# A change to a kernel

A Trainium2 kernel in Tile. Each change is traced through the code before it is run; then its result is given, and at the end why.

## The inputs

From the reference program:

~~~python
D_MODEL = 2048
BATCH = 1
SEQ = 512
DEPTH = 1
HEAD_DIM = 128
N_HEADS_A = 8
N_HEADS_B = 8
D_A = N_HEADS_A * HEAD_DIM
D_B = N_HEADS_B * HEAD_DIM
D_MIX = D_A + D_B
Q_RANK = 512
IDX_HEADS = 16
IDX_DIM = 64
TOPK_MAX = 256
N_BUCKETS = 32
MAX_DISTANCE = 128
Q_BLOCK = 128
N_GROUPS = 4
EXPERTS_PER_GROUP = 8
N_EXPERTS = N_GROUPS * EXPERTS_PER_GROUP
EXPERT_TOPK = 2
D_EXPERT = 512
MOE_BLOCK = 128
N_MOD = 6
EPS = 1e-6
IN_COLS = (Q_RANK, HEAD_DIM, HEAD_DIM, IDX_DIM, IDX_HEADS, D_B, D_B, D_B)
D_IN = sum(IN_COLS)
kernel_name = "hymba_dsa_stickbreak_hmoe_layer"
_drawn_inputs = setup_inputs
def setup_inputs(seed: int = 0) -> dict:
    key = jax.random.key(seed)
    ks = jax.random.split(key, 24)
    f = jnp.float32
    nrm = lambda k, shape, s: jax.random.normal(k, shape, f) * s
    L, D = DEPTH, D_MODEL
    return {
        "x": nrm(ks[0], (BATCH, SEQ, D), 1.0),
        "c": nrm(ks[1], (BATCH, D), 1.0),
        "w_mod": nrm(ks[2], (L, D, N_MOD * D), 0.5 * D ** -0.5),
        "b_mod": nrm(ks[3], (L, N_MOD * D), 0.02),
        "ln1_g": 1.0 + nrm(ks[4], (L, D), 0.02),
        "w_in": nrm(ks[5], (L, D, D_IN), D ** -0.5),
        "q_norm_g": 1.0 + nrm(ks[6], (L, Q_RANK), 0.02),
        "w_q_up": nrm(ks[7], (L, Q_RANK, D_A + IDX_HEADS * IDX_DIM), Q_RANK ** -0.5),
        "q_gain": 1.0 + nrm(ks[8], (L, HEAD_DIM), 0.02),
        "k_gain": 1.0 + nrm(ks[9], (L, HEAD_DIM), 0.02),
        "rel_bias": nrm(ks[10], (N_BUCKETS, N_HEADS_A), 0.5),
        "gn_a": 1.0 + nrm(ks[11], (L, D_A), 0.02),
        "gn_b": 1.0 + nrm(ks[12], (L, D_B), 0.02),
        "w_out": nrm(ks[13], (L, D_MIX, D), D_MIX ** -0.5),
        "ln2_g": 1.0 + nrm(ks[14], (L, D), 0.02),
        "router_g": nrm(ks[15], (L, D, N_GROUPS), D ** -0.5),
        "router_e": nrm(ks[16], (L, D, N_EXPERTS), D ** -0.5),
        "w_gate": nrm(ks[17], (L, N_EXPERTS, D, D_EXPERT), D ** -0.5),
        "w_up": nrm(ks[18], (L, N_EXPERTS, D, D_EXPERT), D ** -0.5),
        "w_down": nrm(ks[19], (L, N_EXPERTS, D_EXPERT, D), D_EXPERT ** -0.5),
    }
def setup_inputs(seed=0):
    import zlib
    import numpy as np
    out = dict(_drawn_inputs(seed))
    spreads = {}
    factors = {'ln1_g': 4.006,
     'q_norm_g': 4.74,
     'q_gain': 8.0,
     'k_gain': 8.0,
     'gn_a': 8.0,
     'gn_b': 7.873,
     'ln2_g': 4.507}
    for name, (base, spread) in spreads.items():
        noise = np.random.default_rng([zlib.crc32(name.encode()), seed]).standard_normal(out[name].shape)
        drawn = base * np.exp(spread * noise) if base else spread * noise
        out[name] = __import__('jax').numpy.asarray(drawn.astype(out[name].dtype))
    for name, factor in factors.items():
        out[name] = (out[name] * factor).astype(out[name].dtype)
    return out
~~~

## The kernel

This version passes the check below. Parts that the changes do not touch are left out, as marked.

~~~python
import math
from contextlib import ExitStack
import numpy as np
import concourse.bass as bass
import concourse.tile as tile
from concourse import mybir
from concourse.bass import ds
from concourse._compat import with_exitstack
F32 = mybir.dt.float32
F32R = mybir.dt.float32r
BF = mybir.dt.bfloat16
I32 = mybir.dt.int32
AF = mybir.ActivationFunctionType
OP = mybir.AluOpType
AX = mybir.AxisListType
PSUM = bass.MemoryType.PSUM
P = 128
S = 512
D = 2048
HD = 128
NA = 848
NE = 32
EPS = 1e-6
NEG = -1e30
SEL = -3e38
CAP = 64
V_SC1, V_SH1, V_SC2, V_SH2, V_LN1, V_LN2, V_C = (16 * i for i in range(7))
V_QN, V_QG, V_KG, V_GA, V_GB = 112, 116, 117, 118, 126
NV = 134
C_ID, C_US, C_CM, C_SK, C_EI, C_D8, C_D4, C_K, C_T = 0, 128, 256, 384, 400, 432, 440, 444, 508
NC_ = 516
AWAY = 4096
ORDER = ("B0", "B4", "Q2", "Q3", "Q0", "Q1", "B1", "B3", "B5")
SEGS = ("B0 B4 Q2 Q3", "Q0 Q1 B1", "B3", "B5", "O0 O1", "O2 O3 O4 O5")
MODS = (20, 2, 6, 12, 4, 17)
RATES = (1.2, 1.4, 1.1, 1.5, 0.6, 0.95, 0.2, 0.8, 0.65)
ROOM = (3, 3, 4)
PRE = 3
FAR = ("B0",)
class Lanes:
    def __init__(self, n):
        self.q, self.owed, self.k = [[] for _ in range(n)], 0.0, 0
    def add(self, lane, *gs):
        self.q[lane] += gs
    def tick(self, n=1.0):
        self.owed += n * len(self.q)
        while self.owed >= 1:
            self.owed -= 1
            q = self.q[self.k]
            self.k = (self.k + 1) % len(self.q)
            if q and next(q[0], StopIteration) is StopIteration:
                q.pop(0)
    def until(self, cond):
        while not cond():
            self.tick()
    def drain(self):
        self.until(lambda: not any(self.q))
@with_exitstack
def tile_hybrid_layer(ctx: ExitStack, tc, A, out, dbg=None):
    nc = tc.nc
    xT, w_mod, rel_bias = (A[k] for k in ("xT", "w_mod", "rel_bias"))
    w_gate, w_up, w_down = A["w_gate"], A["w_up"], A["w_down"]
    sm = ctx.enter_context(tc.tile_pool(name="sm", bufs=1))
    big = ctx.enter_context(tc.tile_pool(name="big", bufs=23))
    ps = ctx.enter_context(tc.tile_pool(name="ps", bufs=4, space=PSUM))
    ctx.enter_context(tc.manual_schedule())
    def slot(shape, dt=F32, name="b"):
        t = big.tile(shape, dt, name=name, tag="b")
        return t
    def bank(tag, name, dt=F32):
        t = ps.tile([P, 512], dt, name=name, tag=tag)
        return t
    V, G, T, SC, Q = nc.vector, nc.gpsimd, nc.tensor, nc.scalar, nc.sync
    def act(o, i, f=AF.Copy, **kw):
        return SC.activation(o, i, f, **kw)
    def mm(o, l, r, start, stop, skip=False):
        return T.matmul(o, l, r, start=start, stop=stop, skip_group_check=skip)
    def debug(name, ap):
        if dbg is not None and name in dbg:
            G.dma_start(dbg[name], ap)
    def k2(shape, name, dt=F32):
        t = sm.tile(shape, dt, name=name, tag="k2", bufs=4)
        return t
    vecs = sm.tile([P, NV], F32, name="vecs")
    cst = sm.tile([P, NC_], F32, name="cst")
    ohd = k2([32, 384], "ohd")
    relb = sm.tile([32, 8], F32, name="relb")
    Q.dma_start(vecs, A["vecs"])
    xt = []
    def load_x(c):
        t = slot([P, 4, S], name=f"xt{c}")
        for e in range(2):
            Q.dma_start(t[:, 2 * e:2 * e + 2], xT.rearrange("(c e p j) t -> c e p j t", c=4, e=2, j=2)[c, e])
        xt.append(t)
    G.dma_start(cst, A["cst"])
    G.dma_start(ohd, A["ohd"])
    G.dma_start(relb, rel_bias)
    ident = cst[:, C_ID:C_ID + 128]
    one1 = sm.tile([P, 1], F32, name="one1")
    V.memset(one1, 1.0)
    mone1 = sm.tile([P, 1], F32, name="mone1")
    V.memset(mone1, -1.0)
    ones, mones = (t.to_broadcast([P, P]) for t in (one1, mone1))
    eps = sm.tile([P, 1], F32, name="eps")
    V.memset(eps, EPS)
    negU = sm.tile([P, P], F32, name="negU")
    cmask = cst[:, C_CM:C_CM + 128]
    ustrict = cst[:, C_US:C_US + 128]
    identb = sm.tile([P, P], BF, name="identb")
    smaskb = sm.tile([P, P], BF, name="smaskb")
    nc.scalar.preload_act_table_set("natural_log_exp_and_others")
    sil = sm.tile([P, 16], F32, name="sil")
    act(sil, vecs[:, V_C:V_C + 16], AF.Exp, scale=-1.0)
    V.tensor_scalar(sil, sil, 1.0, None, op0=OP.add)
    V.reciprocal(sil, sil)
    V.tensor_tensor(sil, sil, vecs[:, V_C:V_C + 16], op=OP.mult)
    def rstd(o, i, n):
        act(o, i, AF.Ln, scale=1.0 / n, bias=eps)
        act(o, o, AF.Exp, scale=-0.5)
        t = sm.tile(list(o.shape), F32, name="rt", tag="tmp", bufs=3)
        V.scalar_tensor_tensor(t, i, n * EPS, o, op0=OP.add, op1=OP.mult)
        V.scalar_tensor_tensor(t, t, 1.0 / n, o, op0=OP.mult, op1=OP.mult)
        V.tensor_scalar(t, t, -0.5, 1.5, op0=OP.mult, op1=OP.add)
        V.tensor_tensor(o, o, t, op=OP.mult)
    w_mod_v = w_mod.rearrange("(p i) n -> p i n", i=16)
    w_g_v = w_gate.rearrange("e (c p j) f -> e c p j f", c=4, j=4)
    w_u_v = w_up.rearrange("e (c p j) f -> e c p j f", c=4, j=4)
    w_d_v = w_down.rearrange("e (j p) d -> e j p d", p=P)
    w_dc_v = w_down.rearrange("e (j p) d -> e p j d", p=P)
    SH1, SC1, G1, SH2, SC2, G2 = range(6)
    def src(it):
        k = it[0]
        if k == "m":
            _, v, c, q = it
            if c is None:
                return w_mod_v[:, q, v * D:v * D + D], [P, D]
            o, n, r = PIECES[c]
            return A["w_m1"][c, v, q].rearrange("p (r n) -> p r n", r=r), [P, r, n]
        if k == "A":
            _, c, h = it
            return A["w_a"][c, h].rearrange("p (j n) -> p j n", j=2), [P, 2, NA]
        if k == "B":
            _, n, c = it
            return A["w_b"][n, c].rearrange("e p (j n) -> p e j n", j=2), [P, 2, 2, 512]
        if k == "Q":
            return A["w_q"][it[1]].rearrange("p (j n) -> p j n", j=4), [P, 4, 512]
        if k == "O":
            _, c, q = it
            return A["w_o"][c, q].rearrange("p (j n) -> p j n", j=4), [P, 4, 512]
        if k == "g":
            return w_g_v[it[1], it[2]], [P, 4, 512]
        if k == "u":
            return w_u_v[it[1], it[2]], [P, 4, 512]
        if it[1] >= NE - 2:
            return w_dc_v[it[1]][..., 512 * it[2]:512 * it[2] + 512], [P, 4, 512]
        return w_d_v[it[1], it[2]], [P, D]
    PIECES = tuple((256 * d, 256, 8) for d in range(8))
    items = []
    def halves(w):
        return [w] if w[0] == "A" else [w + (0,), w + (1,)]
    for d, (o, n, r) in enumerate(PIECES):
        mod = [("m", v, d, q) for v in (SH1, SC1) for q in range(16 // r)]
        es = [(o // 512, o % 512 // 256 + e) for e in range(n // 256)]
        wa, wb = ([k + e for e in es] for k in (("A",), ("B", 2)))
        k = len(mod) // 2
        items += mod[:k] + wa + mod[k:] + wb
    later = [("m", v, None, q) for v in (SC2, G1, SH2, G2) for q in range(16)]
    early, later = later[:PRE], later[PRE:]
    items += early
    def spread(ws, n):
        ws = [p for w in ws for p in halves(w)]
        for k, w in enumerate(ws):
            items.append(w)
            for _ in range(n * (k + 1) // len(ws) - n * k // len(ws)):
                items.append(later.pop(0))
    work = {n: [("B", int(n[1]), c) for c in range(4)] if n[0] == "B" else [("Q", int(n[1]))] for n in ORDER}
    OSEG = ((0, 0, 2), (1, 0, 2), (0, 2, 4), (1, 2, 4), (2, 0, 4), (3, 0, 4))
    work.update({f"O{k}": [("O", c, q) for q in range(a, b)] for k, (c, a, b) in enumerate(OSEG)})
    seg = [sum((work[n] for n in names.split()), []) for names in SEGS]
    for ws, n in zip(seg, MODS):
        spread(ws, n)
    n_phase1 = len(items)
    for n in range(NE // 2):
        items += [(k, 2 * n + r, c) for k in "gud" for c in range(4) for r in range(2)]
    raw, begun, n_loaded = {}, set(), 0
    def load_to(n):
        nonlocal n_loaded
        while n_loaded < min(n, len(items)):
            it = items[n_loaded]
            n_loaded += 1
            if it[0] in "BQO":
                it = it[:-1]
                if it in begun:
                    continue
                begun.add(it)
            ap, shape = src(it)
            t = slot(shape, name="w_" + "_".join(map(str, it)))
            if it[0] == "B":
                for e in range(2):
                    Q.dma_start(t[:, e], ap[:, e])
            else:
                Q.dma_start(t, ap)
            raw[it] = t
    deferred = []
    def later_run():
        for d in deferred:
            d[0] -= 1
        while deferred and deferred[0][0] <= 0:
            deferred.pop(0)[1]()
    modc = sm.tile([P, 64], F32, name="modc")
    a1, sh1, a2, sh2 = (modc[:, 16 * i:16 * i + 16] for i in range(4))
    accs, rowv = {}, {}
    def gemv(acc, w, s, first):
        if first:
            V.tensor_scalar(acc, w, s, None, op0=OP.mult)
        else:
            V.scalar_tensor_tensor(acc, w, s, acc, op0=OP.mult, op1=OP.add)
    def mod_chunk(v, c, q, lag):
        w = raw.pop(("m", v, c, q))
        if c is None:
            if q == 0:
                accs[v] = slot([P, D], name=f"accv{v}")
                if v in (G1, G2):
                    G.memset(accs[v], 0.0)
                    G.dma_start(accs[v][0:1], A["b_gate"][int(v == G2):int(v == G2) + 1])
            gemv(accs[v], w, sil[:, q:q + 1], q == 0 and v not in (G1, G2))
            if q == 15:
                for b in range(4):
                    deferred.append([lag + b // 2, lambda b=b: mod_done(v, b, accs[v][:, 512 * b:512 * b + 512])])
            return
        o, n, r = PIECES[c]
        if q == 0:
            accs[v, c] = k2([P, n], f"acc{v}{c}") if v == SH1 and c else bank("at", f"md{v}{c}")
        acc = accs[v, c]
        for i in range(r):
            s = sil[:, r * q + i:r * q + i + 1]
            if v == SC1 or c == 0:
                k = 32 * (i % 4)
                mm(acc[k:k + 32, :n], s.to_broadcast([P, 32]), w[:, i], q == 0 and i < 4, r * q + i >= 12, True)
            else:
                gemv(acc, w[:, i], s, q == 0 and i == 0)
    def first_cols(c):
        o, n, _ = PIECES[c]
        return n // 256, slice(o // 128, (o + n) // 128)
    def turned(v, c):
        pb = accs.pop((v, c))
        e, k = first_cols(c)
        row = sm.tile([P, 256 * e], F32, name="row", tag="tmp", bufs=3)
        act(row, pb[:, :256 * e])
        yield
        for m in range(e):
            for j in range(2):
                T.transpose(pb[:, 256 * m + 128 * j:256 * m + 128 * j + 128],
                            row[:, 256 * m:256 * m + 256].rearrange("r (p j) -> r j p", j=2)[:, j], ident)
        dst, bo = ((sh1, V_SH1), (a1, V_SC1))[v == SC1]
        V.tensor_reduce(dst[:, k], pb[:, :256 * e].rearrange("p (j i r) -> p j r i", i=4, r=32)[:, :, 0], axis=AX.X, op=OP.add)
        V.tensor_tensor(dst[:, k], dst[:, k], vecs[:, bo + k.start:bo + k.stop], op=OP.add)
        if v == SC1:
            V.scalar_tensor_tensor(a1[:, k], a1[:, k], 1.0, vecs[:, V_LN1 + k.start:V_LN1 + k.stop],
                                   op0=OP.add, op1=OP.mult)
    def sh1_done(c):
        pb, acc = bank("at", f"sh1{c}"), accs.pop((SH1, c))
        e, k = first_cols(c)
        l = acc.rearrange("p (m q j) -> p m j q", m=e, j=2)
        for m in range(e):
            for j in range(2):
                for q in range(4):
                    qs = slice(32 * q, 32 * q + 32)
                    mm(pb[qs, 2 * m + j:2 * m + j + 1], l[:, m, j, qs], one1, True, True)
        V.tensor_tensor(sh1[:, k], pb[:, :2 * e], vecs[:, V_SH1 + k.start:V_SH1 + k.stop], op=OP.add)
    def mod_done(v, c, acc):
        pb = bank("at", f"md{v}{c}")
        if v in (G1, G2):
            mm(pb, ones, acc, True, True)
            act(acc, pb)
            rowv[v] = accs[v]
            return
        l = acc.rearrange("p (q j) -> p j q", j=4)
        for j in range(4):
            for q in range(4):
                qs = slice(32 * q, 32 * q + 32)
                mm(pb[qs, j:j + 1], l[:, j, qs], one1, True, True)
        cs = slice(4 * c, 4 * c + 4)
        bo, dst = {SC2: (V_SC2, a2), SH2: (V_SH2, sh2)}[v]
        V.tensor_tensor(dst[:, cs], pb[:, :4], vecs[:, bo + 4 * c:bo + 4 * c + 4], op=OP.add)
        if v == SC2:
# ... lines 287 to 289 left out
    def split(src_t, shape, name):
        h, l = slot(shape, F32R, name=name + "H"), slot(shape, F32R, name=name + "L")
        act(h, src_t)
        V.tensor_tensor(l, src_t, h.bitcast(F32), op=OP.subtract)
        return h, l
    def make_h(c, j):
        if j == 0:
            hH.append(slot([P, 4, S], F32R, name=f"h{c}H"))
            hL.append(slot([P, 4, S], F32R, name=f"h{c}L"))
        k = 4 * c + j
        t, h = xt[c][:, j], hH[c][:, j]
        act(t, t, AF.Identity, scale=a1[:, k:k + 1], bias=sh1[:, k:k + 1])
        act(h, t)
        V.tensor_tensor(hL[c][:, j], t, h.bitcast(F32), op=OP.subtract)
        if j == 3:
            debug(f"hH{c}", hH[c].bitcast(F32))
            debug(f"hL{c}", hL[c].bitcast(F32))
    HL, low_eng = {}, [V]
    def w_chunk(it):
        if it[0] == "A":
            HL[it] = split(raw.pop(it), [P, 2, NA], "wa")
            return
        h = it[-1]
        w = raw.pop(it[:-1]) if h else raw[it[:-1]]
        t = slot([P, 2, 2, 512], F32R, name="hl")
        s = w[:, h] if it[0] == "B" else w[:, 2 * h:2 * h + 2]
        act(t[:, 0], s)
        low_eng[0].tensor_tensor(t[:, 1], s, t[:, 0].bitcast(F32), op=OP.subtract)
        HL[it] = (t[:, 0], t[:, 1])
    AHEAD, LAG = 3, 2
    n_done = 0
    def advance(it, lag):
        nonlocal n_done
        target = it if isinstance(it, int) else items.index(it)
        while n_done <= target:
            load_to(n_done + 1 + AHEAD)
            cur = items[n_done]
            n_done += 1
            if cur[0] == "m":
                mod_chunk(*cur[1:], lag)
            else:
                w_chunk(cur)
        load_to(n_done + AHEAD)
    V.tensor_copy(identb, ident)
    V.tensor_scalar(smaskb, ustrict, -NEG, NEG, op0=OP.mult, op1=OP.add)
    V.tensor_scalar(negU, ustrict, -1.0, None, op0=OP.add)
    pb = bank("at", "b31")
    mm(pb[:8, :384], relb, ohd, True, True)
    brow = k2([8, 384], "brow")
    b31 = sm.tile([8, 1], F32, name="b31")
    V.tensor_copy(b31, pb[:8, 0:1])
    V.tensor_scalar(brow, pb[:8, :384], b31, None, op0=OP.subtract)
    dram = ctx.enter_context(tc.tile_pool(name="dram", bufs=1, space=bass.MemoryType.DRAM))
    bd = dram.tile([8, 384], F32, name="bd")
    G.dma_start(bd, brow)
    rb = sm.tile([P, S], F32, name="rb", tag="rb", bufs=2)
# ... lines 346 to 348 left out
    AHEAD = 6
    load_to(6)
    for c in range(4):
        sq = slot([P, 4, S], name=f"xsq{c}")
        act(sq, xt[c], AF.Square)
        sr = sm.tile([P, S], F32, name="sqr", tag="tmp", bufs=3)
        V.tensor_tensor(sq[:, 0:2], sq[:, 0:2], sq[:, 2:4], op=OP.add)
        V.tensor_tensor(sr, sq[:, 0], sq[:, 1], op=OP.add)
        mm(pss, ones, sr, c == 0, c == 3)
    rstd(rb, pss, D)
    def times_rb(c, js, eng):
        for j in js:
            eng.tensor_tensor(xt[c][:, j], xt[c][:, j], rb, op=OP.mult)
    times_rb(0, range(2), V)
    tb = []
    def make_tb():
        hank = slot([P, 8, 256], name="hank")
        G.dma_start(hank, bass.AP(tensor=bd.tensor, offset=bd.offset, ap=[[1, P], [384, 8], [1, 256]]))
# ... lines 367 to 382 left out
    def three(o, l, r, first, last):
        mm(o, l[0], r[0], first, False, True)
        mm(o, l[0], r[1], False, False, True)
        mm(o, l[1], r[0], False, last, True)
    def add_to(o, pb, first):
        if first:
            act(o, pb)
        else:
            V.tensor_tensor(o, o, pb, op=OP.add)
    def piece(d):
        o, n, _ = PIECES[d]
        c = o // 512
        es = range(o % 512 // 256, (o % 512 + n) // 256)
        js = [2 * e + j for e in es for j in range(2)]
        A, B = ({e: HL.pop(k + (e,)) for e in es} for k in (("A", c), ("B", 2, c)))
        first, last = d == 0, d == len(PIECES) - 1
        def w(W, j, cs):
            return [t[:, j % 2, cs] for t in W[j // 2]]
        def h(j, ts=slice(0, S)):
            return hH[c][:, j, ts], hL[c][:, j, ts]
        for j in js:
            for n in range(4):
                three(cq_ps[n], w(A, j, slice(128 * n, 128 * n + 128)), h(j), first and j == 0, last and j == 3)
# ... lines 406 to 410 left out
        pb = bank("at", "ka")
        for j in js:
            three(pb, w(A, j, slice(512, 640)), h(j), j == js[0], j == js[-1])
        add_to(kp, pb, first)
        yield
        for i in range(2):
            pb = bank("at", "nat")
            for t in range(2):
                for j in js:
                    three(pb[:, 208 * t:208 * t + 208], h(j, slice(256 * i + 128 * t, 256 * i + 128 * t + 128)),
                          w(A, j, slice(640, 848)), j == js[0] and t == 0, j == js[-1])
            add_to(nat[:, 2 * i:2 * i + 2], pb[:, :416].rearrange("p (t n) -> p t n", t=2), first)
            yield
        for i in range(4):
            pb = bank("at", "B2")
            for j in js:
                three(pb, w(B, j, slice(128 * i, 128 * i + 128)), h(j), j == js[0], j == js[-1])
            add_to(kb[0][:, i], pb, first)
            yield
# ... lines 430 to 456 left out
    def first_main():
        for it in early:
            advance(it, 0)
            yield
        yield from range(3 - PRE)
        for h in range(2):
            advance((ORDER[0][0], int(ORDER[0][1]), 0, h), 0)
            yield
# ... lines 465 to 476 left out
    AHEAD = 3
    ksq = sm.tile([P, S], F32, name="ksq", tag="tmp", bufs=3)
    act(ksq, kp, AF.Square)
    cqH, cqL = [], []
    def chain_a():
# ... lines 482 to 489 left out
        kd = sm.tile([P, 4, 2, 64], F32, name="kd", tag="tmp", bufs=3)
# ... lines 491 to 493 left out
        rc = sm.tile([P, S], F32, name="rc", tag="rb", bufs=2)
        rk = sm.tile([P, S], F32, name="rk", tag="rb", bufs=2)
# ... lines 496 to 498 left out
        for n in range(4):
            V.scalar_tensor_tensor(cq[:, n], cq[:, n], vecs[:, V_QN + n:V_QN + n + 1], rc,
                                   op0=OP.mult, op1=OP.mult)
            act(h[:, n], cq[:, n])
            V.tensor_tensor(l[:, n], cq[:, n], h[:, n].bitcast(F32), op=OP.subtract)
            yield
        cqH.append(h)
        cqL.append(l)
        debug("cq", cq)
        kq = sm.tile([P, 1], F32, name="kq")
        V.tensor_tensor(kq, vecs[:, V_KG:V_KG + 1], vecs[:, V_QG:V_QG + 1], op=OP.mult)
        V.tensor_scalar(kq, kq, HD ** -0.5, None, op0=OP.mult)
        V.scalar_tensor_tensor(kp, kp, kq, rk, op0=OP.mult, op1=OP.mult)
# ... lines 512 to 514 left out
        act(absw, nat[:, :, 192:208], AF.Abs, scale=1.0 / 32)
        act(sgnw, nat[:, :, 192:208], AF.Sign)
        yield
        act(kidx, pt)
        debug("kp", kp)
        debug("kidx", kidx)
        yield
    qa, qi = [None, None], [None, None]
    rq = sm.tile([P, 2, 4, 4], F32, name="rq")
    qb_done, kb_done, vb_done = [False, False], [True, False], [False, False]
    mbanks = {}
    def main_b(n, c, h):
        wH, wL = HL.pop(("B", n, c, h))
        if c == 0 and h == 0:
            mbanks["b"] = [bank("mm", f"B{n}{i}") for i in range(4)]
        pm = mbanks["b"]
        for i in range(4):
            for jj in range(2):
                j = 2 * h + jj
                first, last = c == 0 and j == 0, c == 3 and j == 3
                a, b = hH[c][:, j], hL[c][:, j]
                s = slice(128 * i, 128 * i + 128)
                if n < 4:
                    mm(pm[i], wH[:, jj, s], a, first, False)
                    mm(pm[i], wH[:, jj, s], b, False, False)
                    mm(pm[i], wL[:, jj, s], a, False, last)
                else:
                    mm(pm[i], a[:, s], wH[:, jj], first, False)
                    mm(pm[i], a[:, s], wL[:, jj], False, False)
                    mm(pm[i], b[:, s], wH[:, jj], False, last)
            if c == 3 and h == 1:
                lst = (qb, kb, vb)[n // 2]
                if i == 0:
                    lst[n % 2] = slot([P, 4, S], name=f"B{n}")
                act(lst[n % 2][:, i], pm[i], scale=HD ** -0.5 if n < 2 else 1.0)
                if i == 3:
                    (qb_done, kb_done, vb_done)[n // 2][n % 2] = True
                    debug(f"B{n}", lst[n % 2])
            yield
        if n == 5 and h == 1:
            h_left[0] -= 1
    def main_q(n, h):
        wH, wL = HL.pop(("Q", n, h))
        if h == 0:
            mbanks["b"] = [bank("mm", f"Q{n}{i}") for i in range(4)]
        pm = mbanks["b"]
        for i in range(4):
            for jj in range(2):
                j = 2 * h + jj
                a, b = cqH[0][:, j], cqL[0][:, j]
                s = slice(128 * i, 128 * i + 128)
                mm(pm[i], wH[:, jj, s], a, j == 0, False)
                mm(pm[i], wH[:, jj, s], b, False, False)
                mm(pm[i], wL[:, jj, s], a, False, j == 3)
            if h == 1:
                lst = qi if n >= 2 else qa
                if i == 0:
                    lst[n % 2] = slot([P, 4, S], name=f"Q{n}")
                act(lst[n % 2][:, i], pm[i])
            yield
        if h == 1 and n < 2:
            lanes.add(2, q_norm(n))
    def q_norm(n):
        pq = bank("at", "qss")
        for i in range(4):
            sq = sm.tile([P, S], F32, name="qsq", tag="tmp", bufs=3)
            act(sq, qa[n][:, i], AF.Square)
            yield
            for tt in range(4):
                mm(pq[:, 4 * i + tt:4 * i + tt + 1], sq[:, 128 * tt:128 * tt + 128], one1, True, True)
        rstd(rq[:, n], pq[:, :16].rearrange("p (i t) -> p i t", i=4), HD)
        yield
        rq_done[n] = True
    rq_done = [False, False]
    sel = [None] * 4
    indexed, selected = [None, False, False, False], [True, False, False, False]
    def index(i):
        W = 128 * (i + 1)
        sel[i] = acc = k2([P, W], f"sel{i}")
        G.memset(acc[:, :W - 128], 0.0)
        G.tensor_copy(acc[:, W - 128:], cmask)
        for h2 in range(0, 16, 2):
            pbs = [bank("at", f"ix{k}") for k in range(2)]
            for k, pb in enumerate(pbs):
                r = slice(64 * k, 64 * k + 64)
                mm(pb[:, :W], qi[h2 // 8][r, (h2 // 2) % 4, 128 * i:128 * i + 128], kidx[r, :W], True, True)
            yield
            for k, pb in enumerate(pbs):
                rt = sm.tile([P, S], F32, name="rt", tag="tmp", bufs=3)
                act(rt[:, :W], pb[:, :W], AF.Relu, scale=absw[:, i, h2 + k:h2 + k + 1])
                V.scalar_tensor_tensor(acc, rt[:, :W], sgnw[:, i, h2 + k:h2 + k + 1], acc, op0=OP.mult, op1=OP.add)
                if k == 0:
                    yield
        debug(f"score{i}", acc)
        indexed[i] = True
        yield
    def topk(i):
        while not indexed[i]:
            yield
        W = 128 * (i + 1)
        acc = sel[i]
        for r in range(16):
            m8 = sm.tile([P, 8], F32, name="m8", tag="m8", bufs=2)
            V.max(out=m8, in_=acc)
            V.match_replace(out=acc, in_to_replace=m8, in_values=acc, imm_value=SEL)
            yield
        V.tensor_scalar(acc, acc, SEL, NEG, op0=OP.not_equal, op1=OP.mult)
        selected[i] = True
        yield
    def dsa(i, hp):
        W = 128 * (i + 1)
        ts = slice(128 * i, 128 * i + 128)
        g, h0 = hp // 2, 2 * (hp % 2)
        while not (selected[i] and rq_done[g] and tb):
            yield
        both = slot([P, 2, 2, S], name="lg")
        lg, pT = both[:, 0], both[:, 1].rearrange("p a b -> p (a b)").rearrange("p (b n) -> p b n", b=4)
        nm = sm.tile([P, 6], F32, name="nm", tag="nm", bufs=2)
        mk = cmask if i == 0 else sel[i]
        for hh in range(2):
            pb = bank("at", "lgp")
            mm(pb[:, :W], qa[g][:, h0 + hh, ts], kp[:, :W], True, True)
            yield
            V.scalar_tensor_tensor(lg[:, hh, :W], pb[:, :W], rq[:, g, h0 + hh, i:i + 1], mk,
                                   op0=OP.mult, op1=OP.add)
        if i == 0:
            V.tensor_tensor(lg[:, :, :W], lg[:, :, :W], tb[0][:, 2 * hp:2 * hp + 2, 128:], op=OP.add)
        else:
            V.tensor_tensor(lg[:, :, W - 256:W], lg[:, :, W - 256:W], tb[0][:, 2 * hp:2 * hp + 2, :], op=OP.add)
        V.reduce_max(out=nm[:, 0:2], in_=lg[:, :, :W], axis=AX.X, negate=True)
        yield
        for hh in range(2):
            act(lg[:, hh, :W], lg[:, hh, :W], AF.Exp, bias=nm[:, hh:hh + 1], accum_out=nm[:, 2 + hh:3 + hh])
        yield
        V.reciprocal(nm[:, 4:6], nm[:, 2:4])
        for hh in range(2):
            act(lg[:, hh, :W], lg[:, hh, :W], AF.Identity, scale=nm[:, 4 + hh:5 + hh])
        yield
        for b in range(0, i + 1, 2):
            n = min(2, i + 1 - b)
            pb = bank("at", "pTp")
            for k in range(n):
                for hh in range(2):
                    T.transpose(pb[:, 256 * k + 128 * hh:256 * k + 128 * hh + 128],
                                lg[:, hh, 128 * (b + k):128 * (b + k) + 128], ident)
            yield
            act(pT[:, b:b + n], pb[:, :256 * n].rearrange("p (k n) -> p k n", k=n))
        yield
        po = bank("at", "po")
        for b in range(i + 1):
            mm(po[:, :256], nat[:, b, 0:128], pT[:, b], b == 0, b == i)
        yield
        act(qa[g][:, h0:h0 + 2, ts], po[:, :256].rearrange("p (h t) -> p h t", h=2))
        dsa_left[0] -= 1
    dsa_left = [16]
    ssb = [None, None]
    pk = [slice(o, o + 512 - 128 * j) for j, o in enumerate((0, 512, 896, 1152))]
    todo, weighed = list(range(8)), []
    def stick(h):
        g, hh = divmod(h, 4)
        q, k = qb[g], kb[g]
        opened[0] += 1
        buf = slot([P, 1664], name="st")
        tot = buf[:, 1152:1664]
        for js in ((2, 3), (1,), (0,)):
            o = pk[js[0]].start
            at = {j: slice(pk[j].start - o, pk[j].stop - o) for j in js}
            n = at[js[-1]].stop
            z = bank("at", "z")[:, :n]
            for j in js:
                zj = z[:, at[j]]
                mm(zj, k[:, hh, 128 * j:128 * j + 128], q[:, hh, 128 * j:], j == js[0], False, True)
                mm(zj[:, 0:128], identb, smaskb, False, False, True)
            yield
            e = buf[:, o:o + n]
            act(e, z, AF.Abs)
            act(e, e, AF.Exp, scale=-1.0)
            act(e, e, AF.Ln, bias=one1)
            yield
            V.scalar_tensor_tensor(e, z, 0.0, e, op0=OP.max, op1=OP.add)
            yield
            if js == (2, 3):
                mm(z[:, 128:256], mones, e[:, 256:384], False, False, True)
                G.tensor_tensor(tot[:, 384:], e[:, 128:256], e[:, 256:384], op=OP.add)
            else:
                mm(z[:, 128:], mones, tot[:, 128 * js[0] + 128:], False, False, True)
            for j in js:
                mm(z[:, at[j]], negU, e[:, at[j]], False, j == js[-1], True)
            if js == (1,):
                G.tensor_tensor(tot[:, 256:], tot[:, 256:], e[:, 128:], op=OP.add)
            if js[0]:
                G.tensor_copy(tot[:, 128 * js[0]:128 * js[0] + 128], e[:, 0:128])
            yield
            act(e, z, AF.Exp)
            yield
        weighed.append((h, buf))
    def stick_pv(h, buf):
        g, hh = divmod(h, 4)
        po = bank("at", "pob")
        for j in (3, 2, 1, 0):
            mm(po[:, 128 * j:], vb[g][:, j, 128 * hh:128 * hh + 128], buf[:, pk[j]], j == 3, j == 0, True)
        yield
        act(qb[g][:, hh], po)
        if ssb[g] is None:
            ssb[g] = k2([P, S], f"ssb{g}")
            act(ssb[g], po, AF.Square)
        else:
            t = sm.tile([P, S], F32, name="sqt", tag="tmp", bufs=3)
            act(t, po, AF.Square)
            G.tensor_tensor(ssb[g], ssb[g], t, op=OP.add)
        stick_left[0] -= 1
        opened[0] -= 1
        yield
    opened = [0]
    def room():
        return ROOM[0] if len(todo) > 4 else ROOM[1] if dsa_left[0] else ROOM[2] if h_left[0] > 2 else 5
    def sticks(left=0):
        while stick_left[0] > left:
            if weighed and vb_done[weighed[0][0] // 4]:
                yield from stick_pv(*weighed.pop(0))
            elif len(todo) > left and opened[0] < room() and kb_done[todo[0] // 4] and qb_done[todo[0] // 4]:
                yield from stick(todo.pop(0))
            else:
                yield
    stick_left = [8]
    oS = {}
    def norm_o(n, o, gn):
        while (dsa_left, stick_left)[n][0]:
            yield
        if n == 0:
            ss = [k2([P, S], "ssa")]
            act(ss[0], o[0][:, 0], AF.Square)
            for h in range(1, 8):
                sq = sm.tile([P, S], F32, name="osq", tag="tmp", bufs=3)
                act(sq, o[h // 4][:, h % 4], AF.Square)
                G.tensor_tensor(ss[0], ss[0], sq, op=OP.add)
                yield
        else:
            ss = ssb[:1]
            V.tensor_tensor(ss[0], ssb[0], ssb[1], op=OP.add)
        yield
        pb = bank("at", f"on{n}")
        for g, sq in enumerate(ss):
            mm(pb, ones, sq, g == 0, g == len(ss) - 1)
        r = sm.tile([P, S], F32, name=f"ro{n}", tag="rb", bufs=2)
        yield
        rstd(r, pb, 1024)
        yield
        for g in range(2):
            while not h_left[0] <= 2:
                yield
            h, l = (slot([P, 4, S], F32R, name=f"o{n}{g}{z}") for z in "HL")
            for hh in range(5):
                if hh < 4:
                    k = gn + 4 * g + hh
                    V.scalar_tensor_tensor(o[g][:, hh], o[g][:, hh], vecs[:, k:k + 1], r, op0=OP.mult, op1=OP.mult)
                    act(h[:, hh], o[g][:, hh])
                if hh:
                    i = hh - 1
                    V.tensor_tensor(l[:, i], o[g][:, i], h[:, i].bitcast(F32), op=OP.subtract)
                    if i % 2:
                        yield
            oS[n, g] = h, l
            debug(f"o{n}{g}", o[g])
    h_left = [4]
    lanes = Lanes(4)
    main = []
    for n in ORDER:
        main += [(n[0], int(n[1])) + (c, h) if n[0] == "B" else (n[0], int(n[1]), h)
                 for c in range(4 if n[0] == "B" else 1) for h in range(2)]
    def steps(name, rate):
        for it in (it for it in main if it[0] + str(it[1]) == name):
            advance(it, LAG)
            nx = main.index(it) + (2 if name in FAR else 1)
            if nx < len(main):
                advance(main[nx], LAG)
            for _ in (main_b if it[0] == "B" else main_q)(*it[1:]):
                lanes.tick(rate)
            later_run()
    lanes.add(0, chain_a())
    lanes.add(1, make_tb())
    steps("B0", 0.5)
    lanes.drain()
    lanes.add(2, sticks(4))
    lanes.add(3, sticks(4))
    steps("B4", RATES[0])
    steps("Q2", RATES[0])
    steps("Q3", RATES[0])
    low_eng[0] = G
    lanes.add(0, index(1), index(2), index(3), sticks())
    lanes.add(1, topk(1), topk(2), topk(3), norm_o(0, qa, V_GA))
    steps("Q0", RATES[1])
    steps("Q1", RATES[1])
    lanes.add(2, *(dsa(i, hp) for i in range(4) for hp in (0, 2)), sticks())
    lanes.add(3, *(dsa(i, hp) for i in range(4) for hp in (1, 3)), sticks(), norm_o(1, qb, V_GB))
    steps("B1", RATES[2])
    steps("B3", RATES[3])
    low_eng[0] = V
    steps("B5", RATES[4])
    lanes.until(lambda: (0, 1) in oS)
    out_v = out.rearrange("(t p) d -> p t d", p=P)
    x1 = []
    ssx = sm.tile([P, 4, 4], F32, name="ssx")
    Rs = slot([P, 2, 16, 36], name="router")
    R0, R3 = Rs[:, 0], Rs[:, 1]
    G.dma_start(R0, A["router"].rearrange("p (j n) -> p j n", j=16))
    rowb = sm.tile([P, 36], F32, name="rowb")
    rt = [None]
    oneb = sm.tile([P, 1], BF, name="oneb")
    tokv = sm.tile([P, 4, 5], BF, name="tokv")
    def router_b():
        V.tensor_copy(identb, ustrict)
        V.tensor_copy(oneb, one1)
        V.tensor_copy(tokv[:, :, 0:2].rearrange("p t n -> p n t"),
                      cst[:, C_T:C_T + 8].rearrange("p (n t) -> p n t", n=2))
        pb = bank("at", "rowb")
        for j in range(16):
            mm(pb[:, :36], sh2[:, j:j + 1].to_broadcast([P, P]), R0[:, j], j == 0, j == 15)
        V.tensor_copy(rowb, pb[:, :36])
    def router_w():
        V.tensor_tensor(R3, R0, a2[:, :, None].to_broadcast([P, 16, 36]), op=OP.mult)
        rt[0] = bank("at", "router")
    def main_o(c, q, h, start, stop):
        wH, wL = HL.pop(("O", c, q, h))
        if start:
            mbanks["b"] = [bank("mm", f"O{c}{i}") for i in range(4)]
        if q == 0 and h == 0:
            xc = slot([P, 4, 512], name=f"x1_{c}")
            Q.dma_start(xc, A["x"][c].rearrange("p (t d) -> p t d", t=4))
            x1.append(xc)
        pm = mbanks["b"]
        oH, oL = oS[q // 2, q % 2]
        for t in range(4):
            ts = slice(128 * t, 128 * t + 128)
            for jj in range(2):
                j = 2 * h + jj
                first, last = start and jj == 0, stop and jj == 1
                mm(pm[t], oH[:, j, ts], wH[:, jj], first, False)
                mm(pm[t], oH[:, j, ts], wL[:, jj], False, False)
                mm(pm[t], oL[:, j, ts], wH[:, jj], False, last)
            if (c, q, h) == (3, 3, 1):
                add_up(c, t, pm)
                keep(c, t)
                if t:
                    turn(c, t - 1)
                if t > 1:
                    route(c, t - 2)
            yield
        if stop:
            if c == 3:
                turn(c, 3)
                route(c, 2)
                route(c, 3)
                V.tensor_reduce(rs, ssx, axis=AX.X, op=OP.add)
                rstd(r2, rs, D)
            while len(deferred) > (2 if c == 3 else 0):
                later_run()
            if c < 3:
                for t in range(4):
                    add_up(c, t, pm)
                if q == 3:
                    keep(c)
                    lanes.add(0, resid(c))
    r2, rs = (sm.tile([P, 4], F32, name=n) for n in ("r2", "rs"))
    x1T = {}
    def add_up(c, t, pm):
        tmp = sm.tile([P, S], F32, name="mix", tag="tmp", bufs=3)
        V.tensor_tensor(tmp, pm[t], rowv[G1][:, 512 * c:512 * c + 512], op=OP.mult)
        V.tensor_tensor(x1[c][:, t], x1[c][:, t], tmp, op=OP.add)
    x1d = dram.tile([S, D], F32, name="x1d")
    def keep(c, t=None):
        ts = slice(0, 4) if t is None else slice(t, t + 1)
        G.dma_start(x1d.rearrange("(t p) d -> p t d", p=P)[:, ts, 512 * c:512 * c + 512], x1[c][:, ts])
    def turn(c, t):
        pt = bank("at", "x1t")
        for j in range(4):
            T.transpose(pt[:, 128 * j:128 * j + 128], x1[c][:, t].rearrange("p (k j) -> p j k", j=4)[:, j], ident)
        x1T[t] = sm.tile([P, S], F32, name="x1T", tag="rb", bufs=2)
        jk = sm.tile([P, S], F32, name="jk", tag="tmp", bufs=3)
        if (c, t) == (3, 3):
            act(jk, x1[c][:, t], AF.Square, accum_out=ssx[:, t, c:c + 1])
            act(x1T[t], pt)
        else:
            act(x1T[t], pt)
            act(jk, x1[c][:, t], AF.Square, accum_out=ssx[:, t, c:c + 1])
    def route(c, t):
        for j in range(4):
            mm(rt[0][:, 36 * t:36 * t + 36], x1T[t][:, 128 * j:128 * j + 128], R3[:, 4 * c + j],
               c == 0 and t == 0 and j == 0, c == 3 and t == 3 and j == 3, True)
    def resid(c):
        if c == 0:
            router_w()
        if c == 2:
            router_b()
        for t in range(5):
            if t < 4:
                turn(c, t)
            if t:
                route(c, t - 1)
            yield
        debug(f"x1_{c}", x1[c])
# ... lines 916 to 934 left out
    def st(shape, name):
        return sm.tile(shape, F32, name=name)
# ... lines 937 to 943 left out
    def part(shape):
        n, o = math.prod(shape[1:]), used[0]
        used[0] += n
        v = scratch[:, o:o + n]
        return v if len(shape) == 2 else v.rearrange("p (a b) -> p a b", a=shape[1])
    def bc(v, n):
        return v[:, :, None].to_broadcast([P, 4, n])
    def exps(o, i, m, n, name):
        z = part([P, 4])
        V.tensor_tensor(o, i, bc(m, n), op=OP.subtract)
        act(o, o, AF.Exp)
        V.tensor_reduce(z, o, axis=AX.X, op=OP.add)
        V.reciprocal(z, z)
        return z
    def first_max(oh, m, i, order, n, name):
        V.reduce_max(out=m, in_=i, axis=AX.X)
        V.tensor_tensor(oh, i, bc(m, n), op=OP.is_equal)
        V.tensor_tensor(oh, oh, order[:, None, :].to_broadcast([P, 4, n]), op=OP.mult)
        w = part([P, 4])
        V.reduce_max(out=w, in_=oh, axis=AX.X)
        V.tensor_tensor(oh, oh, bc(w, n), op=OP.is_equal)
# ... lines 965 to 968 left out
    tmp = sm.tile([P, 4, 4, 8], F32, name="lsel", tag="tmp", bufs=3)
    V.tensor_tensor(tmp, le, ohg[:, :, :, None].to_broadcast([P, 4, 4, 8]), op=OP.mult)
    l8, p8 = part([P, 4, 8]), part([P, 4, 8])
    V.tensor_reduce(l8, tmp.rearrange("p t g e -> p t e g"), axis=AX.X, op=OP.add)
    oh1, oh2, m1, m2 = part([P, 4, 8]), part([P, 4, 8]), part([P, 4]), part([P, 4])
    first_max(oh1, m1, l8, d8, 8, "fm1")
    V.scalar_tensor_tensor(p8, oh1, NEG, l8, op0=OP.mult, op1=OP.add)
    first_max(oh2, m2, p8, d8, 8, "fm2")
    ohu = part([P, 4, 8])
    V.tensor_tensor(ohu, oh1, oh2, op=OP.add)
    M, Mu = k2([P, 2, 4, 32], "M"), sm.tile([P, 4, 32], BF, name="Mu")
    def spread_out(o, oh):
        V.tensor_tensor(o.rearrange("p t (g e) -> p t g e", g=4), ohg[:, :, :, None].to_broadcast([P, 4, 4, 8]),
                        oh[:, :, None, :].to_broadcast([P, 4, 4, 8]), op=OP.mult)
# ... lines 983 to 990 left out
    V.tensor_copy(tokv[:, :, 2], r2)
    V.tensor_tensor(ra, r2, tokv[:, :, 2], op=OP.subtract)
    V.tensor_copy(tokv[:, :, 3], ra)
    V.tensor_tensor(rb_, ra, tokv[:, :, 3], op=OP.subtract)
    V.tensor_copy(tokv[:, :, 4], rb_)
    pm0 = part([P, 4, 2])
    V.scalar_tensor_tensor(pm0, Mu[:, :, 0:2], float(-AWAY), pos[:, :, 0:2], op0=OP.mult, op1=OP.add)
    ohk = sm.tile([P, 4, 2, 64], BF, name="ohk", tag="tmp", bufs=3)
# ... lines 999 to 1003 left out
    f5, g0 = st([P, 5], "f5"), sm.tile([P, 6], F32, name="gs", tag="gs", bufs=3)
    gi0 = sm.tile([P, 2], I32, name="gi0")
# ... lines 1006 to 1009 left out
    HALF = D // 2
# ... lines 1011 to 1020 left out
    posE = sm.tile([P, 4, 32], F32, name="posE", tag="tmp", bufs=3)
# ... lines 1022 to 1024 left out
    for i in range(2):
        kt = sm.tile([P, 4, 32], F32, name="kt", tag="tmp", bufs=3)
# ... lines 1027 to 1032 left out
    V.tensor_tensor(p8, p8, oh2, op=OP.mult)
    V.tensor_reduce(p2, p8, axis=AX.X, op=OP.add)
    V.tensor_tensor(p2, p2, z8, op=OP.mult)
    den = part([P, 4])
    V.tensor_tensor(den, z8, p2, op=OP.add)
    V.reciprocal(den, den)
    V.tensor_tensor(den, den, zg, op=OP.mult)
# ... lines 1040 to 1043 left out
    def match(sk):
        oT = k2([P, S], "oT", F32R)
        t1 = sm.tile([P, S], F32, name="t1", tag="tmp", bufs=3)
        V.tensor_scalar(t1, rows[:, 0], sk, None, op0=OP.is_equal)
        V.scalar_tensor_tensor(oT, rows[:, 1], sk, t1, op0=OP.is_equal, op1=OP.add)
        return oT
    def find(sk, xs):
        oT = match(sk)
        g = sm.tile([P, 6], F32, name="gs", tag="gs", bufs=3)
        gi = sm.tile([P, 1], I32, name="gi", tag="gi", bufs=3)
        t2 = sm.tile([P, S], F32, name="t2", tag="tmp", bufs=3)
        V.scalar_tensor_tensor(t2, oT.bitcast(F32), 1.0, toki, op0=OP.mult, op1=OP.mult, accum_out=g[:, 0:1])
# ... lines 1056 to 1059 left out
        t3 = sm.tile([P, S], F32, name="t3", tag="tmp", bufs=3)
        V.scalar_tensor_tensor(t3, oT.bitcast(F32), 1.0, rrow, op0=OP.mult, op1=OP.mult, accum_out=g[:, 2:3])
        return oT, g
    def gates(sk, g):
        for i in range(2):
            t2 = sm.tile([P, S], F32, name="t2", tag="tmp", bufs=3)
            V.scalar_tensor_tensor(t2, rows[:, i], sk, rows[:, 2 + i], op0=OP.is_equal, op1=OP.mult,
                                   accum_out=g[:, 3 + i:4 + i])
        V.tensor_tensor(g[:, 5:6], g[:, 3:4], g[:, 4:5], op=OP.add)
        return g[:, 5:6]
    def normed(xs, g, cs=slice(0, D)):
        V.tensor_scalar(xs[:, cs], xs[:, cs], g[:, 2:3], None, op0=OP.mult)
    def turn_x(xe, xs, c):
        pb = bank("at", "ga")
        for j in range(4):
            T.transpose(pb[:, 128 * j:128 * j + 128],
                        xs[:, 512 * c:512 * c + 512].rearrange("p (k j) -> p j k", j=4)[:, j], ident)
        for j in range(4):
            k = 4 * c + j
            act(xe[:, k], pb[:, 128 * j:128 * j + 128], AF.Identity, bias=sh2[:, k:k + 1], scale=a2[:, k:k + 1])
    def turn_first(xe, xs):
        for h, eng in enumerate((SC, V)):
            pb = bank("at", f"ga{h}")
            for i in range(2):
                T.transpose(pb[:, 128 * i:128 * i + 128],
                            xs[:, 0:512].rearrange("p (k j) -> p j k", j=4)[:, 2 * h + i], ident)
            for i in range(2):
                k, s = 2 * h + i, slice(128 * i, 128 * i + 128)
                if h:
                    V.tensor_scalar(xe[:, k], pb[:, s], a2[:, k:k + 1], sh2[:, k:k + 1], op0=OP.mult, op1=OP.add)
                else:
                    act(xe[:, k], pb[:, s], AF.Identity, bias=sh2[:, k:k + 1], scale=a2[:, k:k + 1])
    acc = x1
    def gated(y, g, yH, yL, q):
        cs = slice(512 * q, 512 * q + 512)
        yt = sm.tile([P, S], F32, name="yt", tag="tmp", bufs=3)
        V.scalar_tensor_tensor(yt, y, g, rowv[G2][:, cs], op0=OP.mult, op1=OP.mult)
        act(yH[:, cs], yt)
        V.tensor_tensor(yL[:, cs], yt, yH[:, cs].bitcast(F32), op=OP.subtract)
    def combine(oT, yH, yL, q, t, tag="at"):
        pb = bank(tag, "cb")
        cs = slice(512 * q, 512 * q + 512)
        ts = slice(128 * t, 128 * t + 128)
        mm(pb, oT[:, ts], yH[:, cs], True, False)
        mm(pb, oT[:, ts], yL[:, cs], False, True)
        return lambda: V.tensor_tensor(acc[q][:, t], pb, acc[q][:, t], op=OP.add)
    def add_pair(oT, yH, yL):
        for q in range(4):
            for f in [combine(oT, yH, yL, q, t, "mm") for t in range(4)]:
                f()
            yield
    def last_pair(oT, yH, yL):
        for q in range(4):
            for t in range(4):
                combine(oT, yH, yL, q, t)()
                if t % 2:
                    Q.dma_start(out_v[:, t - 1:t + 1, 512 * q:512 * q + 512], acc[q][:, t - 1:t + 1])
                yield
    AH = 12
    base = n_phase1
    def need(i, k, e, c):
        load_to(base + i + 1 + (14 if i < 8 else AH))
        return raw.pop((k, e, c))
    def flat(g):
        for _ in g:
            pass
    def gate_fn(pb):
        sg = sm.tile([P, S], F32, name="sg", tag="rb", bufs=2)
        act(sg, pb, AF.Silu)
        return sg
    def hidden(sg, pb):
        u = sm.tile([P, S], F32, name="u", tag="rb", bufs=2)
        V.tensor_tensor(u, sg, pb, op=OP.mult)
        return u
    def hidden_t(u):
        pt = bank("at", "uT")
        for f in range(4):
            T.transpose(pt[:, 128 * f:128 * f + 128], u[:, 128 * f:128 * f + 128], ident)
        uT = k2([P, S], "uT")
        act(uT, pt)
        return uT
    def down(py, uT, f, ws):
        for r in range(2):
            hs = slice(64 * r, 64 * r + 64)
            mm(py[hs], uT[:, 128 * f + 64 * r:128 * f + 64 * r + 64], ws[r], f == 0, f == 3, True)
# ... lines 1145 to 1153 left out
    def make_rows():
        rows, more = slot([P, 4, S], name="rows"), slot([P, 2, S], name="more")
        G.dma_start(more[:, 1], A["toki"])
        for dst, pb in zip((rows[:, 0], rows[:, 1], more[:, 0], rows[:, 2], rows[:, 3]), row_ps):
            act(dst, pb)
        xg.append(slot([P, D], name="xg1"))
        G.memset(xg[1], 0.0)
        return rows, more[:, 0], more[:, 1]
    done = iter(())
    NP = NE // 2
# ... lines 1164 to 1198 left out
        py = [bank("mm", f"y{q}") for q in range(4)]
# ... lines 1200 to 1225 left out
    V.tensor_scalar(nbk, cnt, float(CAP), None, op0=OP.is_gt)
    for b in range(1, 4):
        V.scalar_tensor_tensor(nbk, cnt, float(CAP + 128 * b), nbk, op0=OP.is_gt, op1=OP.add)
    tot = st([P, 1], "tot")
    toti = sm.tile([P, 1], I32, name="toti")
    V.tensor_reduce(tot, nbk, axis=AX.X, op=OP.add)
    V.tensor_copy(toti, tot)
    reg = nc.values_load(toti[0:1, 0:1], min_val=0, max_val=16,
                         skip_runtime_bounds_check_because="1024 assignments fill under 16 such blocks")
    with tc.If(reg > 0):
# ... lines 1236 to 1248 left out
        with tc.For_i(0, reg, 1):
            oc = ov[:, 264:272]
            ei = sm.tile([P, 1], I32, name="ei")
# ... lines 1252 to 1255 left out
            V.tensor_scalar(ohe, cst[:, C_EI:C_EI + 32], oc[:, 1:2], None, op0=OP.is_equal)
            V.tensor_tensor(j32, end, nbk, op=OP.subtract)
            V.tensor_tensor(j32, j32, ohe, op=OP.mult)
            V.tensor_reduce(oc[:, 2:3], j32, axis=AX.X, op=OP.add)
            V.tensor_tensor(oc[:, 3:4], num, oc[:, 2:3], op=OP.subtract)
            V.tensor_scalar(oc[:, 3:4], oc[:, 3:4], 128.0, float(CAP), op0=OP.mult, op1=OP.add)
            V.tensor_tensor(oc[:, 3:4], oc[:, 3:4], oc[:, 1:2], op=OP.add)
# ... lines 1263 to 1294 left out
_CST = None
# ... lines 1296 to 1316 left out
def _prepare(inputs):
# ... lines 1318 to 1328 left out
    a = {
# ... lines 1330 to 1338 left out
        "toki": np.tile(np.arange(512, dtype=np.float32) - AWAY, (128, 1)),
    }
    return {k: np.ascontiguousarray(v) for k, v in a.items()}
def kernel(**inputs):
    import concourse.bacc as bacc
    from concourse.bass_utils import run_bass_kernel_spmd
    arrays = _prepare(inputs)
    nc = bacc.Bacc("TRN2", target_bir_lowering=False, num_devices=1)
    aps = {n: nc.dram_tensor(f"in_{n}", a.shape, mybir.dt.from_np(a.dtype), kind="ExternalInput").ap()
           for n, a in arrays.items()}
    o = nc.dram_tensor("out_0_dram", (512, 2048), F32, kind="ExternalOutput").ap()
    with tile.TileContext(nc) as tc:
        tile_hybrid_layer(tc, aps, o)
    r = run_bass_kernel_spmd(nc, [{f"in_{n}": a for n, a in arrays.items()}], core_ids=[0])
    return r.results[0]["out_0_dram"].reshape(1, 512, 2048)
~~~

## The check

Each version is built for the chip and then run in the instruction-level simulator with its race detector on. The run must end, and the outputs must be finite and agree with the reference within bounds. A version can fail by a data race, a semaphore race, a deadlock, NaN or inf, wrong values, a read of memory that it has not written, or a refusal by the build. The simulator fills memory that was never written with NaN and refuses most reads of bytes that still belong to an earlier tile. Tile gives a tile its slot at its first write; tiles of one tag take their slots in the order in which the code first writes them, while other ready work may be reordered; a deadlock over slots is found when the kernel is built.

## Change 1, to the kernel above

~~~diff
--- before.py
+++ after.py
@@ -103,7 +103,7 @@
     ones, mones = (t.to_broadcast([P, P]) for t in (one1, mone1))
     eps = sm.tile([P, 1], F32, name="eps")
     V.memset(eps, EPS)
-    negU = sm.tile([P, P], F32, name="negU")
+    negU = sm.tile([P, P], F32R, name="negU")
     cmask = cst[:, C_CM:C_CM + 128]
     ustrict = cst[:, C_US:C_US + 128]
     identb = sm.tile([P, P], BF, name="identb")
@@ -694,17 +694,22 @@
             V.scalar_tensor_tensor(e, z, 0.0, e, op0=OP.max, op1=OP.add)
             yield
             if js == (2, 3):
+                G.tensor_tensor(tot[:, 384:], e[:, 128:256], e[:, 256:384], op=OP.add)
                 mm(z[:, 128:256], mones, e[:, 256:384], False, False, True)
-                G.tensor_tensor(tot[:, 384:], e[:, 128:256], e[:, 256:384], op=OP.add)
             else:
                 mm(z[:, 128:], mones, tot[:, 128 * js[0] + 128:], False, False, True)
-            for j in js:
-                mm(z[:, at[j]], negU, e[:, at[j]], False, j == js[-1], True)
             if js == (1,):
                 G.tensor_tensor(tot[:, 256:], tot[:, 256:], e[:, 128:], op=OP.add)
             if js[0]:
                 G.tensor_copy(tot[:, 128 * js[0]:128 * js[0] + 128], e[:, 0:128])
-            yield
+            eH, eL = (sm.tile([P, S], F32R, name=n_, tag=t_, bufs=b_)[:, :n] for n_, t_, b_ in (("eH", "rb", 2), ("eL", "tmp", 3)))
+            act(eH, e)
+            V.tensor_tensor(eL, e, eH.bitcast(F32), op=OP.subtract)
+            yield
+            for j in js:
+                mm(z[:, at[j]], negU, eH[:, at[j]], False, False, True)
+            for j in js:
+                mm(z[:, at[j]], negU, eL[:, at[j]], False, j == js[-1], True)
             act(e, z, AF.Exp)
             yield
         weighed.append((h, buf))
~~~

### Trace

**1. Hunks**
- `negU` becomes F32R: SBUF pool `sm`, [128,128], same 512 bytes per partition.
- In `js == (2, 3)`, the GpSimd add into `tot[:, 384:]` moves ahead of the `mones` matmul.
- The `negU` matmuls on `e` leave their place, and the `tot` updates now come before them.
- New tiles `eH` (tag `rb`, 2 slots) and `eL` (tag `tmp`, 3 slots), written by ScalarE and VectorE. The `yield` moves up. Two `negU` matmul loops go into bank `z` (tag `at`), followed by `act(e, z, AF.Exp)`.

**2. `negU` writer and readers.** `V.tensor_scalar(negU, ustrict, -1.0, None, op0=OP.add)` writes it before any `stick`. If `ustrict` is the 0/1 mask its use in `smaskb` implies, the values are 0 and -1, exact under rounding; `_constants` is left out. VectorE already produces F32R into `oT` and `l`. The only printed readers are the new matmuls, whose moving operands are also F32R, so the dtypes pair.

**3. Does the reorder change `tot`?** `tot` is `buf[:, 1152:1664]`. Trip (2,3): o=896, `at[2]`=0:256, `at[3]`=256:384, n=384, `e`=`buf[896:1280]`. So `tot[:, 0:128]` aliases `e[:, 256:384]`. The add writes `buf[1536:1664]` and the copy writes `buf[1408:1536]`, both outside `e`. The `mones` matmul reads only `e`, so the swap is harmless. Trip (1,): o=512, n=384; the matmul reads `tot[:, 256:]` before the add, as written, and the copy fills `buf[1280:1408]`. Trip (0,): n=512, reading `tot[:, 128:]`, all written. Every `tot` update precedes the `Exp` overwrite of `e`.

**4. Shapes, space, values.** `eH` and `eL` are [128,512] at 4 bytes, 2 KiB, equal to `rb` and `sr` in those tags, so nothing grows. Only `[:, :n]` is written and the slices `at[j]` end at n. `eH + eL` rebuilds `e` as in `split`.

**5. PSUM flags.** `z` gets `start` only at `j == js[0]`. The new matmuls add onto columns already written, and `stop` sits on the last `eL` matmul. The skill's "PSUM — Partial Sum Buffer" page states that a matmul without the first flag adds where the bit is set. In one bank with one clearing matmul, the sums are unchanged.

**6. How long do the new tiles hold slots?** `eH` and `eL` are written, then one `yield`, then the matmuls read them. `Lanes.tick` advances lanes in turn, so between write and read each of the other three lanes runs at most one step.

**7. `rb` among sticks alone.** Lanes 2 and 3 run `sticks(4)` together: two `eH` open, two slots. A third would need the first released. In the late phase four lanes can run `sticks`. If sticks A, B, C write `eH` in one round, C's `act` waits on A's matmuls, traced later. Those need only `eH_A`, `eL_A` and earlier TensorE work. C's `eL` waits on VectorE behind `eL_A`. C's step traces no matmul after the write, but a main step `main_b` between ticks can trace matmuls needing `act(t[:, 0], s)` from `w_chunk`. That would close a cycle only with three sticks in the same phase.

**8. `rb` against `norm_o`.** `r = sm.tile(..., tag="rb", bufs=2)` is written by `rstd(r, pb, 1024)`, and read across later yields in the `g` loop. First inside that loop stands `while not h_left[0] <= 2: yield`. `norm_o(0, ...)` on lane 1 starts once `dsa_left` is 0. Sticks 4 to 7 need `kb_done[1]`, set at the end of B3, and `stick_pv` needs `vb_done[1]` at the end of B5. `h_left` falls only during B5. `room()` has the case `ROOM[2] if h_left[0] > 2 else 5` with `dsa_left` zero, so sticks do run while `r` is being formed or held.

**9. One slot left.** With `r` live over at least four yields plus the wait, lanes 0, 2 and 3 share one `rb` slot. Slots come from a free pool, so sequential sticks reuse it. Two sticks one tick apart: `act(eH_B)` waits on A's matmuls. A's step then traces its matmuls and `Exp`; the matmuls do not depend on ScalarE work behind `eH_B`. Between them the third lane or `main_b` may trace TensorE work. A `mones` matmul in B's own step needs only VectorE's `e`, traced earlier. A `main_b` matmul needs `act` from `w_chunk`; if `advance` falls between `eH_B` and A's matmuls and queues keep traced order under `manual_schedule`, ScalarE, then TensorE, then the slot form a cycle. Sticks open on adjacent ticks when B3 ends, so this alignment is likely.

**10. `tmp`.** `eL` spans one round. `index` and `norm_o` use `tmp` within a step, and `q_norm` holds `sq` across one yield. Three slots can be exceeded in a round. A VectorE write waiting on the slot of `eL_A` has the same shape of cycle, and `at` banks add to it: `z` is held until `Exp`, with four banks for four lanes.

**11. Weighing.** Dtypes, indices, flags and values close. Tile orders the conflicting accesses to these tiles, so no race appears. The open risk is slot contention on `rb` and `tmp`, held across a yield while `r` is resident and three lanes run sticks. The cycle depends on the interleaving and is not proved by count, but it is the likeliest fault, found at build as a deadlock.

Verdict before the run: it deadlocks (chance of passing: 40 in 100).

### Result

The version passed the check. It also gave the right result on a Trainium2 chip.

## Why change 1 passed

A near version deadlocked:

~~~text
DeadlockException: Deadlock detected!
Tile eHL_2140 (needed by I-2141, InstActivation from kernel.py::75) is waiting for a slot of tag 'b' of pool 'big' (bufs=23); all of that tag's slots are held by B0_1863, B2_164, accv4_1449, attA_163, cqsH_1639, cqsL_1640, h0H_232, h0L_233, h1H_551, h1L_552, h2H_892, h2L_893, h3H_1233, h3L_1234, hl_2066, hl_2121, st_1896, st_1902, st_2109, tb_1601, w_B_4_3_2115, w_m_2_None_0_2064, w_m_2_None_1_2119.
If the tiles on a line above must be live at the same time, raise bufs= for their tag or give some of them another tag.
  line 1356, in kernel: with tile.TileContext(nc) as tc:
~~~

From that version to this one:

~~~diff
--- before.py
+++ after.py
@@ -693,23 +693,22 @@
             yield
             V.scalar_tensor_tensor(e, z, 0.0, e, op0=OP.max, op1=OP.add)
-            eHL = slot([P, 2, S], F32R, name="eHL")
-            eH, eL = eHL[:, 0, :n], eHL[:, 1, :n]
-            act(eH, e)
-            G.tensor_tensor(eL, e, eH.bitcast(F32), op=OP.subtract)
-            yield
             yield
             if js == (2, 3):
+                G.tensor_tensor(tot[:, 384:], e[:, 128:256], e[:, 256:384], op=OP.add)
                 mm(z[:, 128:256], mones, e[:, 256:384], False, False, True)
-                G.tensor_tensor(tot[:, 384:], e[:, 128:256], e[:, 256:384], op=OP.add)
             else:
                 mm(z[:, 128:], mones, tot[:, 128 * js[0] + 128:], False, False, True)
-            for j in js:
-                mm(z[:, at[j]], negU, eH[:, at[j]], False, False, True)
-                mm(z[:, at[j]], negU, eL[:, at[j]], False, j == js[-1], True)
             if js == (1,):
                 G.tensor_tensor(tot[:, 256:], tot[:, 256:], e[:, 128:], op=OP.add)
             if js[0]:
                 G.tensor_copy(tot[:, 128 * js[0]:128 * js[0] + 128], e[:, 0:128])
-            yield
+            eH, eL = (sm.tile([P, S], F32R, name=n_, tag=t_, bufs=b_)[:, :n] for n_, t_, b_ in (("eH", "rb", 2), ("eL", "tmp", 3)))
+            act(eH, e)
+            V.tensor_tensor(eL, e, eH.bitcast(F32), op=OP.subtract)
+            yield
+            for j in js:
+                mm(z[:, at[j]], negU, eH[:, at[j]], False, False, True)
+            for j in js:
+                mm(z[:, at[j]], negU, eL[:, at[j]], False, j == js[-1], True)
             act(e, z, AF.Exp)
             yield
~~~

The weak place was the slot for the split of `e`. `eH` and `eL` take `rb` (2 slots) and `tmp` (3 slots), not `slot(...)`. They are written, held over one `yield`, and read in the lane's next step, so at most three lane steps fall between.

A write waiting on `rb` waits for matmuls traced less than one round later. Those stall only if they or TensorE work ahead of them need work that the waiter holds up. `advance(main[nx], LAG)` closes the main route: the weights that `main_b` uses were split one item earlier. Whether a wait on `rb` occurs at all is not shown.

The near version used `eHL = slot([P, 2, S], F32R, name="eHL")`, tag `b`. The message has `eHL_2140`, needed by an `InstActivation` (likely `act(eH, e)`), waiting on 23 of 23 slots. The list counts 23 and holds no other `eHL`: eight `h` tiles, three `st` (matching `ROOM[0]`), two `hl`, and `w_B_4_3_2115`, which places it in B4. The message does not name the cycle; likely the holders' last readers queue behind the waiter.

The rule comes from the message: tiles live together must fit the tag's `bufs`. The Trainium skill does not say. The passing code also calls `slot`, with `room()` and `AHEAD` limiting its use.

The trace in hindsight. Step 9 went wrong: "A `main_b` matmul needs `act` from `w_chunk`; if `advance` falls between `eH_B` and A's matmuls". It assumed that the matmuls after an `advance` read the chunk just split. In `steps`, `advance(main[nx], LAG)` splits the next item, and four yields of `main_b` pass before its use. At B5's rate that is 4 × 0.6 × 4 = 9.6 lane steps, against a window of at most three. Step 7 leans on the same cycle. Step 9's claim that a `mones` matmul "needs only VectorE's `e`" holds for trip (2, 3) alone: in the other trips it reads `tot`, which GpSimd wrote in earlier steps.

Step 7 also says "four lanes can run `sticks`". This is false: lane 1 gets only `make_tb`, `topk` and `norm_o`, so three at most.

Step 10's second fault, "Three slots can be exceeded in a round", was never counted, and the passing version built without a deadlock over `tmp`. Step 11 admitted "not proved by count" and still forecast the deadlock. The indices in step 3 recount correctly.

To carry over. When a change holds a new tile across a `yield` in interleaved lanes, count the live tiles of its tag. Under `manual_schedule`, call a deadlock only after naming what holds the releasing reader behind the waiting write: for instance its place behind that write in one engine's queue, or that the reader, or an instruction traced before it on its engine, needs that write or work behind it.
